# A change to a kernel

A Trainium2 kernel in Tile. Each change is traced through the code before it is run; then its result is given, and at the end why.

## The inputs

From the reference program:

~~~python
D_MODEL = 1024
BATCH = 1
SEQ = 512
DEPTH = 1
GLA_HEADS = 4
GLA_DK = 128
GLA_DV = 256
GLA_RANK = 16
GLA_TAU = 16.0
GLA_CHUNK = 64
MOBA_HEADS = 8
MOBA_DH = 64
MOBA_BLOCK = 256
MOBA_TOPK = 3
MOBA_Q_CHUNK = 16
REL_BUCKETS = 32
REL_MAX_DIST = 128
D_FF = 2816
CONV_W = 3
EPS = 1e-6
N_BRANCHES = 2
NEG_INF = -1e30
GLA_QK_W = GLA_HEADS * GLA_DK
GLA_V_W = GLA_HEADS * GLA_DV
MOBA_W = MOBA_HEADS * MOBA_DH
IN_SPLITS = (GLA_QK_W, GLA_QK_W, GLA_V_W, GLA_V_W, GLA_RANK, MOBA_W, MOBA_W, MOBA_W, N_BRANCHES * D_MODEL)
D_IN = 2 * GLA_QK_W + 2 * GLA_V_W + GLA_RANK + 3 * MOBA_W + N_BRANCHES * D_MODEL
kernel_name = 'gla_moba_gated_hybrid'
_drawn_inputs = setup_inputs
def setup_inputs(seed: int = 0) -> dict:
    key = jax.random.key(seed)
    ks = jax.random.split(key, 16)
    def nrm(k, shape, scale):
        return jax.random.normal(k, shape, jnp.float32) * scale
    return {
        'x': nrm(ks[0], (BATCH, SEQ, D_MODEL), 1.0),
        'rel_bias': nrm(ks[1], (REL_BUCKETS, MOBA_HEADS), 0.5),
        'norm_mix': 1.0 + nrm(ks[2], (DEPTH, D_MODEL), 0.05),
        'w_in': nrm(ks[3], (DEPTH, D_MODEL, D_IN), D_MODEL ** -0.5),
        'w_lr_up': nrm(ks[4], (DEPTH, GLA_RANK, GLA_QK_W), GLA_RANK ** -0.5),
        'b_forget': 1.0 + nrm(ks[5], (DEPTH, GLA_QK_W), 0.5),
        'gla_out_norm': 1.0 + nrm(ks[6], (DEPTH, GLA_V_W), 0.05),
        'w_branch_gla': nrm(ks[7], (DEPTH, GLA_V_W, D_MODEL), GLA_V_W ** -0.5),
        'w_branch_moba': nrm(ks[8], (DEPTH, MOBA_W, D_MODEL), MOBA_W ** -0.5),
        'w_out': nrm(ks[9], (DEPTH, D_MODEL, D_MODEL), D_MODEL ** -0.5),
        'norm_ffn': 1.0 + nrm(ks[10], (DEPTH, D_MODEL), 0.05),
        'w_up': nrm(ks[11], (DEPTH, D_MODEL, 2 * D_FF), D_MODEL ** -0.5),
        'conv_w': nrm(ks[12], (DEPTH, CONV_W, 2 * D_FF), CONV_W ** -0.5),
        'conv_b': nrm(ks[13], (DEPTH, 2 * D_FF), 0.02),
        'w_down': nrm(ks[14], (DEPTH, D_FF, D_MODEL), D_FF ** -0.5),
        'norm_final': 1.0 + nrm(ks[15], (D_MODEL,), 0.05),
    }
def setup_inputs(seed=0):
    import zlib
    import numpy as np
    out = dict(_drawn_inputs(seed))
    spreads = {}
    factors = {'gla_out_norm': 3.16, 'conv_b': 4.025}
    for name, (base, spread) in spreads.items():
        noise = np.random.default_rng([zlib.crc32(name.encode()), seed]).standard_normal(out[name].shape)
        drawn = base * np.exp(spread * noise) if base else spread * noise
        out[name] = jnp.asarray(drawn.astype(out[name].dtype))
    for name, factor in factors.items():
        out[name] = (out[name] * factor).astype(out[name].dtype)
    return out
~~~

## The kernel

This version passes the check below.

~~~python
import math
from contextlib import ExitStack
import concourse.bass as bass
import concourse.masks as masks
import concourse.mybir as mybir
F32 = mybir.dt.float32
F32R = mybir.dt.float32r
I32 = mybir.dt.int32
ACT = mybir.ActivationFunctionType
OP = mybir.AluOpType
P = 128
T = 512
NT = T // P
D = 1024
KD = D // P
GH, DK, DV, RANK = 4, 128, 256, 16
TAU = 16.0
MH, DH = 8, 64
FF = 2816
NF = FF // P
EPS = 1e-6
NEG = -1e30
BUCKETS, MAXDIST = 32, 128
C_QA, C_KA, C_VA, C_RA, C_LR = 0, 512, 1024, 2048, 3072
C_QB, C_KB, C_VB, C_G = 3088, 3600, 4112, 4624
V_GMIX, V_BF, V_GON, V_GFFN, V_CB, V_CW = 0, 8, 12, 20, 28, 72
V_N = V_CW + 3 * 2 * NF
N_U, N_WR, N_WS = 75, 3, 3
AHEAD, N_IDLE, LAST = 2, 14, 3
def hybrid_layer(tc, xT, vecs, rel_bias, onehot, causal, w_qa, w_t, w_lr, w_va, w_vb, w_lr_up,
                 w_gla, w_moba, w_out, w_up, w_down, g_fin, out):
    nc = tc.nc
    with ExitStack() as ctx:
        pool = lambda *a, **k: ctx.enter_context(tc.tile_pool(*a, **k))
        cst = pool(name="cst", bufs=1)
        wp = pool(name="wp", bufs=1)
        up = pool(name="up", bufs=1)
        sp = pool(name="sp", bufs=1)
        ps = pool(name="ps", bufs=1, space=bass.MemoryType.PSUM)
        dr = pool(name="dr", bufs=1, space=bass.MemoryType.DRAM)
        def U(name, dt=F32):
            return up.tile([P, T], dt, name=name, tag="u", bufs=N_U)
        def bank(name):
            return ps.tile([P, T], F32, name=name, tag="bank", bufs=8)
        def small(name, n=4):
            return sp.tile([P, n], F32, name=name, tag=f"small{n}", bufs=16)
        def split(hi, lo, src):
            nc.scalar.activation(hi, src, ACT.Copy)
            nc.vector.tensor_tensor(lo, src, hi.bitcast(F32), OP.subtract)
        def pair(name, src):
            h, l = U(f"{name}_h", F32R), U(f"{name}_l", F32R)
            split(h, l, src)
            return h, l
        def mm3(o, a, b, start, stop):
            (ah, al), (bh, bl) = a, b
            nc.tensor.matmul(o, ah, bh, start=start, stop=False)
            nc.tensor.matmul(o, ah, bl, start=False, stop=False)
            nc.tensor.matmul(o, al, bh, start=False, stop=stop)
        def cut(t, sl):
            return t[0][:, sl], t[1][:, sl]
        jobs = []
        def job(name, src, run, after=None):
            jobs.append([name, src, run, after or []])
        def load(j):
            name, src = jobs[j][:2]
            raw = wp.tile([P, 1024], F32, name=f"{name}_r", tag="wr", bufs=N_WR)
            hi = wp.tile([P, 1024], F32R, name=f"{name}_h", tag="wh", bufs=N_WS)
            lo = wp.tile([P, 1024], F32R, name=f"{name}_l", tag="wl", bufs=N_WS)
            nc.sync.dma_start(raw, src)
            split(hi, lo, raw)
            jobs[j][1] = (hi, lo)
        loaded = 0
        def ahead(n):
            nonlocal loaded
            while loaded < min(n, len(jobs)):
                load(loaded)
                loaded += 1
        def stream():
            for n in range(len(jobs)):
                ahead(n + 1 + AHEAD)
                jobs[n][2](jobs[n][1])
                for step in jobs[n][3]:
                    step()
        zero = cst.tile([P, T], F32R, name="zero")
        nc.vector.memset(zero.bitcast(F32), 0.0)
        idle = bank("idle")
        for _ in range(N_IDLE):
            nc.tensor.matmul(idle, zero[:, 0:P], zero, start=True, stop=True)
        vec = cst.tile([P, V_N], F32, name="vec")
        xraw, wq, hT = [], [], []
        for k in range(KD):
            xr = U(f"xr{k}")
            nc.sync.dma_start(xr, xT[k])
            if k == 0:
                nc.sync.dma_start(vec[:, 0:V_CB], vecs[:, 0:V_CB])
            wr = U(f"wqr{k}")
            nc.sync.dma_start(wr, w_qa[k])
            xraw.append(xr)
            wq.append(wr)
        lr_raw = cst.tile([P, KD, RANK], F32, name="lr_raw")
        nc.sync.dma_start(lr_raw, w_lr)
        wlu = cst.tile([2 * RANK, GH * DK], F32, name="wlu")
        nc.sync.dma_start(wlu, w_lr_up)
        rb = cst.tile([BUCKETS, MH], F32, name="rb")
        nc.gpsimd.dma_start(rb, rel_bias)
        oh = U("oh")
        nc.gpsimd.dma_start(oh[:BUCKETS, : 2 * P], onehot)
        cmask = cst.tile([P, GH, P], I32, name="cmask")
        nc.gpsimd.dma_start(cmask, causal)
        nc.gpsimd.dma_start(vec[:, V_CB:], vecs[:, V_CB:])
        wqs = []
        for k in range(KD):
            g = vec[:, V_GMIX + k : V_GMIX + k + 1]
            h, l = U(f"hh{k}", F32R), U(f"hl{k}", F32R)
            wh, wl = U(f"wqh{k}", F32R), U(f"wql{k}", F32R)
            nc.scalar.activation(h, xraw[k], ACT.Copy, scale=g)
            nc.vector.scalar_tensor_tensor(l, xraw[k], g, h.bitcast(F32), OP.mult, OP.subtract)
            split(wh, wl, wq[k])
            hT.append((h, l))
            wqs.append((wh, wl))
        ident = cst.tile([P, P], F32, name="ident")
        masks.make_identity(nc, ident)
        ones = cst.tile([P, 1], F32, name="ones")
        nc.gpsimd.memset(ones, 1.0)
        mhalf = cst.tile([P, NT], F32, name="mhalf")
        nc.gpsimd.memset(mhalf, -0.5)
        chain = cst.tile([P, T], F32, name="chain")
        nc.gpsimd.memset(chain, 1.0)
        nc.gpsimd.memset(chain[:, 0:T:P], 0.0)
        def rsqrt(name, ss, n, n_cols):
            r = small(name, n_cols)
            nc.vector.tensor_scalar(r, ss, 1.0 / n, EPS, OP.mult, OP.add)
            nc.gpsimd.tensor_tensor(r, r, mhalf[:, :n_cols], OP.pow)
            return r
        def rms_rows(name, sq, row):
            st = bank(f"{name}_st")
            for i in range(NT):
                nc.tensor.matmul(st[:, i : i + 1], sq[:, bass.ts(i, P)], ones, start=True, stop=True)
            col = rsqrt(f"{name}_c", st[:, 0:NT], D, NT)
            b = bank(f"{name}_b")
            for i in range(NT):
                nc.tensor.matmul(b[:, bass.ts(i, P)], col[:, i : i + 1].broadcast_to([P, P]), ident,
                                 start=True, stop=True)
            nc.vector.tensor_copy(row, b)
            return col
        sq = None
        for k in range(KD):
            s = U(f"sq{k}")
            nc.gpsimd.tensor_tensor(s, xraw[k], xraw[k], OP.mult)
            if k == 0:
                sq = s
            else:
                nc.gpsimd.tensor_tensor(sq, sq, s, OP.add)
        qa_ps = [bank(f"qa{m}") for m in range(GH)]
        for k in range(KD):
            for m in range(GH):
                mm3(qa_ps[m], cut(wqs[k], bass.ts(m, P)), hT[k], k == 0, k == KD - 1)
        lr = cst.tile([P, KD, 2 * RANK], F32R, name="lr")
        nc.scalar.activation(lr[:, :, 0:RANK], lr_raw, ACT.Copy)
        nc.vector.tensor_tensor(lr[:, :, RANK:], lr_raw, lr[:, :, 0:RANK].bitcast(F32), OP.subtract)
        lr_ps = bank("lr_ps")
        for k in range(KD):
            nc.tensor.matmul(lr_ps[: 2 * RANK, :], lr[:, k, :], hT[k][0], start=k == 0, stop=False)
            nc.tensor.matmul(lr_ps[: 2 * RANK, :], lr[:, k, :], hT[k][1], start=False, stop=k == KD - 1)
        rrow = cst.tile([P, T], F32, name="rrow")
        rcol = rms_rows("n1", sq, rrow)
        bias_ps = bank("bias_ps")
        nc.tensor.matmul(bias_ps[:MH, : 2 * P], rb, oh[:BUCKETS, : 2 * P], start=True, stop=True)
        FW = 3 * P
        fb = cst.tile([MH, FW], F32, name="fb")
        nc.gpsimd.memset(fb, NEG)
        nc.vector.tensor_copy(fb[:, 0 : 2 * P], bias_ps[:MH, 0 : 2 * P])
        fd = dr.tile([MH, P, FW], F32, name="fd")
        nc.gpsimd.dma_start(fd[:, 0, :], fb)
        for h in range(MH):
            nc.gpsimd.dma_start(fd[h, 1:, :], fd[h, 0:1, :].broadcast_to([P - 1, FW]))
        alr = U("alr")
        nc.vector.tensor_tensor(alr[: 2 * RANK, :], lr_ps[: 2 * RANK, :], rrow[: 2 * RANK, :], OP.mult)
        qa = []
        for m in range(GH):
            q = U(f"qaT{m}")
            nc.vector.scalar_tensor_tensor(q, qa_ps[m], DK ** -0.5, rrow, OP.mult, OP.mult)
            qa.append(q)
        def t_job(name, src, tiles, nk, evac, after=None):
            def run(w):
                o = bank(name)
                for k in range(nk):
                    mm3(o, cut(w, bass.ts(k, P)), tiles[k], k == 0, k == nk - 1)
                evac(o)
            job(name, src, run, after)
        def n_jobs(name, w_src, evac, afters=None):
            n = KD // 2
            os_ = []
            for j in range(n):
                def run(w, j=j):
                    if j == 0:
                        os_.extend(bank(f"{name}{i}") for i in range(NT))
                    for s in range(2):
                        k = 2 * j + s
                        for i in range(NT):
                            mm3(os_[i], cut(hT[k], bass.ts(i, P)), cut(w, bass.ts(s, T)), k == 0, k == KD - 1)
                    if j == n - 1:
                        for i in range(NT):
                            evac(i, os_[i])
                job(f"{name}{j}", w_src[j], run, (afters or {}).get(j))
        qt, kt, qd, ke, dec, ex = {}, {}, {}, {}, {}, {}
        v3 = lambda t: t.rearrange("p (c i) -> p c i", c=NT)
        def decay(h):
            z = bank(f"z{h}")
            nc.tensor.matmul(z, wlu[:, bass.ts(h, P)], alr[: 2 * RANK, :], start=True, stop=True)
            bf = vec[:, V_BF + h : V_BF + h + 1]
            e, m, b = U(f"e{h}"), U(f"m{h}"), U(f"b{h}")
            nc.scalar.activation(e, z, ACT.Abs, bias=bf)
            nc.vector.tensor_scalar(m, z, bf, 0.0, OP.add, OP.min)
            nc.scalar.activation(e, e, ACT.Exp, scale=-1.0)
            nc.scalar.activation(e, e, ACT.Ln, bias=1.0)
            nc.vector.tensor_tensor(m, m, e, OP.subtract)
            nc.vector.tensor_tensor_scan(b, chain, m, 0.0, OP.mult, OP.add)
            b3 = v3(b)
            d1, d2 = U(f"d1{h}"), U(f"d2{h}")
            nc.vector.tensor_tensor(v3(d1), b3, b3[:, :, P // 2 - 1 : P // 2].broadcast_to([P, NT, P]), OP.subtract)
            nc.vector.tensor_tensor(v3(d2), b3[:, :, P - 1 : P].broadcast_to([P, NT, P]), b3, OP.subtract)
            eb, eq = U(f"eb{h}"), U(f"eq{h}")
            nc.scalar.activation(eb, b, ACT.Exp, scale=1.0 / TAU)
            nc.scalar.activation(eq, d1, ACT.Exp, scale=1.0 / TAU)
            nc.scalar.activation(d1, d1, ACT.Exp, scale=-1.0 / TAU)
            nc.scalar.activation(d2, d2, ACT.Exp, scale=1.0 / TAU)
            dc = small(f"dec{h}")
            nc.vector.tensor_copy(dc, eb[:, P - 1 : T : P])
            dec[h] = dc
            nc.vector.tensor_tensor(eq, eq, qa[h], OP.mult)
            nc.vector.tensor_tensor(eb, eb, qa[h], OP.mult)
            qt[h] = eq
            qd[h] = pair(f"qd{h}", eb)
            ex[h] = d1, d2
        kas = {}
        def ka_evac(h):
            def f(o):
                kas[h] = U(f"kaT{h}")
                nc.vector.tensor_tensor(kas[h], o, rrow, OP.mult)
            return f
        def keys(h):
            d1, d2 = ex[h]
            nc.vector.tensor_tensor(d1, d1, kas[h], OP.mult)
            nc.vector.tensor_tensor(d2, d2, kas[h], OP.mult)
            kt[h], ke[h] = d1, d2
        va = {}
        def va_evac(half):
            def f(i, o):
                h, l = U(f"vah{half}{i}", F32R), U(f"val{half}{i}", F32R)
                r = rcol[:, i : i + 1]
                nc.scalar.activation(h, o, ACT.Copy, scale=r)
                nc.vector.scalar_tensor_tensor(l, o, r, h.bitcast(F32), OP.mult, OP.subtract)
                va[half, i] = (h, l)
            return f
        S = {}
        o_n, at, kes = {}, {}, {}
        def gla_a(c):
            tc_ = bass.ts(c, P)
            a_ps = bank(f"a_ps{c}")
            for h in range(GH):
                nc.tensor.matmul(a_ps[:, bass.ts(h, P)], kt[h][:, tc_], qt[h][:, tc_], start=True, stop=True)
            a = U(f"a{c}")
            nc.gpsimd.memset(a, 0.0)
            nc.vector.copy_predicated(a, cmask.rearrange("p h i -> p (h i)"), a_ps)
            at[c] = pair(f"at{c}", a)
            if c < NT - 1:
                ke_ps = bank(f"ke_ps{c}")
                for h in range(GH):
                    nc.tensor.transpose(ke_ps[:, bass.ts(h, P)], ke[h][:, tc_], ident)
                kes[c] = pair(f"ke{c}", ke_ps)
        def gla_b(c):
            tc_ = bass.ts(c, P)
            val = lambda h: cut(va[h // 2, c], bass.ts(h % 2, DV))
            if c < NT - 1:
                s_ps = [bank(f"s_ps{c}{i}") for i in range(2)]
                for h in range(GH):
                    mm3(s_ps[h // 2][:, bass.ts(h % 2, DV)], cut(kes[c], bass.ts(h, P)), val(h), True, True)
                for i in range(2):
                    s = U(f"s{c}{i}")
                    if c == 0:
                        nc.vector.tensor_copy(s, s_ps[i])
                    else:
                        for hh in range(2):
                            w_ = bass.ts(hh, DV)
                            nc.vector.scalar_tensor_tensor(s[:, w_], S[c, i][0][:, w_], dec[2 * i + hh][:, c : c + 1],
                                                           s_ps[i][:, w_], OP.mult, OP.add)
                    S[c + 1, i] = (s, pair(f"s{c}{i}", s))
            o_ps = [bank(f"o_ps{c}{i}") for i in range(2)]
            for h in range(GH):
                o = o_ps[h // 2][:, bass.ts(h % 2, DV)]
                mm3(o, cut(at[c], bass.ts(h, P)), val(h), True, c == 0)
                if c > 0:
                    mm3(o, cut(qd[h], tc_), cut(S[c, h // 2][1], bass.ts(h % 2, DV)), False, True)
            ss = small(f"ss{c}")
            for h in range(GH):
                junk = sp.tile([P, DV], F32, name=f"junk{c}{h}", tag="junk", bufs=2)
                nc.scalar.activation(junk, o_ps[h // 2][:, bass.ts(h % 2, DV)], ACT.Square, accum_out=ss[:, h : h + 1])
            r = rsqrt(f"ro{c}", ss, DV, GH)
            for i in range(2):
                n_ = U(f"on{c}{i}")
                for hh in range(2):
                    nc.vector.tensor_scalar(n_[:, bass.ts(hh, DV)], o_ps[i][:, bass.ts(hh, DV)],
                                            r[:, 2 * i + hh : 2 * i + hh + 1], None, OP.mult)
                o_n[c, i] = n_
        def rows(o, n, scale, name):
            t = U(name)
            for half in range(2):
                nc.vector.scalar_tensor_tensor(t[bass.ts(half, DH), :], o[bass.ts(n, DH), :], scale,
                                               rrow[bass.ts(n, DH), :], OP.mult, OP.mult)
            return t
        qs, ks, vb = {}, {}, {}
        def qb_evac(p):
            def f(o):
                for n in range(2):
                    d = rows(o, n, DH ** -0.5, f"qb2{p}{n}")
                    q = U(f"qs{p}{n}", F32R)
                    nc.scalar.activation(q, d, ACT.Copy)
                    nc.vector.tensor_tensor(q[DH:, :], d[DH:, :], q[DH:, :].bitcast(F32), OP.subtract)
                    qs[2 * p + n] = q
            return f
        def kb_evac(p):
            def f(o):
                for n in range(2):
                    ks[2 * p + n] = pair(f"kb{p}{n}", rows(o, n, 1.0, f"kb2{p}{n}"))
            return f
        def vb_evac(i, o):
            r = rcol[:, i : i + 1]
            for g in range(2):
                t = U(f"vb{g}{i}", F32R)
                t4 = t.rearrange("p (h s d) -> p h s d", h=4, s=2)
                o3 = o[:, bass.ts(g, 4 * DH)].rearrange("p (h d) -> p h d", h=4)
                nc.scalar.activation(t4[:, :, 0, :], o3, ACT.Copy, scale=r)
                nc.vector.scalar_tensor_tensor(t4[:, :, 1, :], o3, r, t4[:, :, 0, :].bitcast(F32), OP.mult, OP.subtract)
                vb[g, i] = t
        lg, pt, ob, biases = {}, {}, {}, {}
        def bias_load(h):
            bias = U(f"bias{h}")
            nc.gpsimd.dma_start(bias[:, 2 * P :], bass.AP(tensor=fd.tensor, offset=fd.offset + h * P * FW + P - 1,
                                                          ap=[[FW - 1, P], [1, 2 * P]]))
            nc.gpsimd.tensor_copy(bias[:, : 2 * P], bias[:, 2 * P : 2 * P + 1].broadcast_to([P, 2 * P]))
            biases[h] = bias
        def att_a(h):
            mx, sm = small(f"mx{h}"), small(f"sm{h}")
            rows_ = []
            for i in range(NT):
                w_ = P * (i + 1)
                l_ps = bank(f"l_ps{h}{i}")
                q = qs[h][:, bass.ts(i, P)]
                nc.tensor.matmul(l_ps[:, :w_], q, ks[h][0][:, :w_], start=True, stop=False)
                nc.tensor.matmul(l_ps[:, :w_], q, ks[h][1][:, :w_], start=False, stop=True)
                l = U(f"lg{h}{i}")
                nc.vector.tensor_tensor_reduce(l[:, :w_], l_ps[:, :w_], biases[h][:, T - w_:], 1.0, -3e38,
                                               OP.add, OP.max, mx[:, i : i + 1])
                rows_.append(l)
            nc.vector.tensor_scalar(mx, mx, -1.0, None, OP.mult)
            for i in range(NT):
                w_ = P * (i + 1)
                nc.scalar.activation(rows_[i][:, :w_], rows_[i][:, :w_], ACT.Exp, bias=mx[:, i : i + 1],
                                     accum_out=sm[:, i : i + 1])
            nc.vector.reciprocal(sm, sm)
            for i in range(NT):
                w_ = P * (i + 1)
                nc.vector.tensor_scalar(rows_[i][:, :w_], rows_[i][:, :w_], sm[:, i : i + 1], None, OP.mult)
            lg[h] = rows_
        def att_b(h):
            pt[h] = []
            for j in range(NT):
                w_ = T - P * j
                p_ps = bank(f"p_ps{h}{j}")
                for i in range(j, NT):
                    nc.tensor.transpose(p_ps[:, bass.ts(i - j, P)], lg[h][i][:, bass.ts(j, P)], ident)
                ph, pl = U(f"ph{h}{j}", F32R), U(f"pl{h}{j}", F32R)
                split(ph[:, :w_], pl[:, :w_], p_ps[:, :w_])
                pt[h].append((ph[:, :w_], pl[:, :w_]))
        def att_c(h):
            if h % 2 == 0:
                ob[h // 2] = U(f"obh{h // 2}", F32R), U(f"obl{h // 2}", F32R)
            o = bank(f"ob_ps{h}")
            for j in range(NT):
                v = vb[h // 4, j][:, bass.ts(h % 4, P)]
                for s in range(2):
                    nc.tensor.matmul(o[:, P * j :], v, pt[h][j][s], start=j == 0 and s == 0, stop=j == NT - 1 and s == 1)
            lo = U(f"obx{h}")
            sl = bass.ts(h % 2, DH)
            oh_, ol_ = ob[h // 2]
            nc.scalar.activation(lo[sl, :], o[DH:, :], ACT.Copy)
            nc.vector.tensor_tensor(lo[sl, :], o[:DH, :], lo[sl, :], OP.add)
            split(oh_[sl, :], ol_[sl, :], lo[sl, :])
        ras, gts, oa = {}, {}, {}
        def row_evac(d, m, name):
            def f(o):
                d[m] = U(f"{name}{m}")
                nc.vector.tensor_tensor(d[m], o, rrow, OP.mult)
            return f
        def oa_fin(m):
            s = U(f"sg{m}")
            nc.scalar.activation(s, ras[m], ACT.Sigmoid)
            nc.vector.scalar_tensor_tensor(s, ras[m], vec[:, V_GON + m : V_GON + m + 1], s, OP.mult, OP.mult)
            t_ps = bank(f"oaT{m}")
            w_ = bass.ts(m % 4, P)
            for c in range(NT):
                nc.tensor.transpose(t_ps[:, bass.ts(c, P)], o_n[c, m // 4][:, w_], ident)
            nc.vector.tensor_tensor(s, t_ps, s, OP.mult)
            oa[m] = pair(f"oa{m}", s)
        mix, h2T, x2T, x2 = {}, {}, {}, {}
        NM = MH * DH // P
        def bb_job(mm, after=None):
            def run(w):
                for s in range(2):
                    m = 2 * mm + s
                    o = bank(f"bb{m}")
                    for k in range(NM):
                        mm3(o, cut(w, bass.ts(s * NM + k, P)), ob[k], k == 0, k == NM - 1)
                    g = gts[KD + m]
                    nc.scalar.activation(g, g, ACT.Sigmoid)
                    nc.vector.tensor_tensor(g, o, g, OP.mult)
            job(f"bb{mm}", w_moba[mm], run, after)
        def ba_evac(m):
            def f(o):
                g = gts[m]
                nc.scalar.activation(g, g, ACT.Sigmoid)
                nc.vector.tensor_tensor(g, o, g, OP.mult)
                nc.vector.tensor_tensor(g, g, gts[KD + m], OP.add)
                mix[m] = pair(f"mix{m}", g)
            return f
        sq2 = {}
        def x_load(m):
            x2T[m] = U(f"x2T{m}")
            nc.sync.dma_start(x2T[m], xT[m])
        def out_evac(m):
            def f(o):
                t = x2T[m]
                nc.vector.tensor_tensor(t, o, t, OP.add)
                g = vec[:, V_GFFN + m : V_GFFN + m + 1]
                h, l = U(f"h2h{m}", F32R), U(f"h2l{m}", F32R)
                nc.scalar.activation(h, t, ACT.Copy, scale=g)
                nc.vector.scalar_tensor_tensor(l, t, g, h.bitcast(F32), OP.mult, OP.subtract)
                h2T[m] = (h, l)
                s = U(f"sq2{m}")
                nc.scalar.activation(s, t, ACT.Square)
                if m == 0:
                    sq2[0] = s
                else:
                    nc.gpsimd.tensor_tensor(sq2[0], sq2[0], s, OP.add)
            return f
        row2 = cst.tile([P, T], F32, name="row2")
        def x2_back(i, half):
            t_ps = bank(f"x2_ps{i}{half}")
            for q in range(4):
                nc.tensor.transpose(t_ps[:, bass.ts(q, P)], x2T[4 * half + q][:, bass.ts(i, P)], ident)
            x2[i, half] = U(f"x2{i}{half}")
            nc.scalar.activation(x2[i, half], t_ps, ACT.Copy)
        ys, gT = {}, {}
        def up_evac(f, half):
            def run(o):
                e = half * NF + f
                y, u = U(f"y{half}_{f}"), U(f"u{half}_{f}")
                w_ = lambda j: vec[:, V_CW + 3 * e + j : V_CW + 3 * e + j + 1]
                nc.vector.tensor_tensor(u, o, row2, OP.mult)
                nc.scalar.activation(y, u, ACT.Identity, scale=w_(2), bias=vec[:, V_CB + e : V_CB + e + 1])
                nc.vector.scalar_tensor_tensor(y[:, 1:], u[:, : T - 1], w_(1), y[:, 1:], OP.mult, OP.add)
                nc.vector.scalar_tensor_tensor(y[:, 2:], u[:, : T - 2], w_(0), y[:, 2:], OP.mult, OP.add)
                ys[half] = y
                if half:
                    a, b = ys[0], ys[1]
                    nc.scalar.activation(a, a, ACT.Silu)
                    nc.vector.tensor_tensor(a, a, b, OP.mult)
                    gT[f] = pair(f"g{f}", a)
            return run
        fo, wd = {}, {}
        gf = []
        def down_mm(f, i, half):
            mm3(fo[i, half], cut(gT[f], bass.ts(i, P)), cut(wd[f], bass.ts(half, T)), f == 0, f == NF - 1)
        def down_job(f):
            def run(w):
                if f == 0:
                    fo.update({(i, half): bank(f"fo{i}{half}") for i in range(NT) for half in range(2)})
                    for half in range(2):
                        t = U(f"gf{half}")
                        nc.sync.dma_start(t, g_fin[bass.ts(half, T)].partition_broadcast(P))
                        gf.append(t)
                wd[f] = w
                if f < NF - LAST:
                    for i in range(NT):
                        for half in range(2):
                            down_mm(f, i, half)
                if f == NF - 1:
                    for i in range(NT):
                        final(i)
            job(f"wd{f}", w_down[f], run)
        def final(i):
            s3 = small(f"s3{i}")
            for half in range(2):
                for f in range(NF - LAST, NF):
                    down_mm(f, i, half)
                r = x2[i, half]
                nc.vector.tensor_tensor(r, fo[i, half], r, OP.add)
                j_ = U(f"jf{i}{half}")
                nc.scalar.activation(j_, r, ACT.Square, accum_out=s3[:, half : half + 1])
            nc.vector.tensor_tensor(s3[:, 2:3], s3[:, 0:1], s3[:, 1:2], OP.add)
            r3 = rsqrt(f"r3{i}", s3[:, 2:3], D, 1)
            for half in range(2):
                r = x2[i, half]
                nc.vector.scalar_tensor_tensor(r, r, r3, gf[half], OP.mult, OP.mult)
                nc.sync.dma_start(out[bass.ts(i, P), bass.ts(half, T)], r)
        do = lambda f, *a: (lambda: f(*a))
        for h in range(GH):
            t_job(f"ka{h}", w_t[h], hT, KD, ka_evac(h), [do(decay, h), do(keys, h)])
        for half in range(2):
            n_jobs(f"va{half}", w_va[half], va_evac(half))
        gla = [[do(gla_a, 0)], [do(gla_b, 0), do(gla_a, 1)], [do(gla_b, 1), do(gla_a, 2)],
               [do(gla_b, 2), do(gla_a, 3)], [do(gla_b, 3)], [], [], []]
        for p in range(MH // 2):
            t_job(f"qb{p}", w_t[4 + p], hT, KD, qb_evac(p), gla[2 * p])
            t_job(f"kb{p}", w_t[8 + p], hT, KD, kb_evac(p), gla[2 * p + 1])
        n_jobs("vb", w_vb, vb_evac, {1: [do(bias_load, 0)], 2: [do(bias_load, 1)]})
        slots = [[] for _ in range(3 * KD + 4)]
        for h in range(MH):
            a = (h * 5) // 2
            slots[a].append(do(att_a, h))
            slots[a + 2].append(do(att_b, h))
            slots[a + 3].append(do(att_c, h))
            if h + 2 < MH:
                slots[a].append(do(bias_load, h + 2))
        for m in range(KD):
            slots[20 + m // 2].append(do(oa_fin, m))
        for m in range(KD):
            t_job(f"ra{m}", w_t[12 + m], hT, KD, row_evac(ras, m, "ra"), slots[m])
        for m in range(2 * KD):
            t_job(f"g{m}", w_t[20 + m], hT, KD, row_evac(gts, m, "gt"), slots[KD + m])
        for mm in range(KD // 2):
            bb_job(mm, [])
        for m in range(KD):
            t_job(f"ba{m}", w_gla[m], oa, KD, ba_evac(m), [do(x_load, m)])
        for m in range(KD):
            t_job(f"xo{m}", w_out[m], mix, KD, out_evac(m))
        jobs[-1][3].append(lambda: rms_rows("n2", sq2[0], row2))
        for f in range(NF):
            t_job(f"ua{f}", w_up[f], h2T, KD, up_evac(f, 0), [do(x2_back, f // 2, f % 2)] if f < 2 * NT else None)
            t_job(f"ub{f}", w_up[NF + f], h2T, KD, up_evac(f, 1))
        for f in range(NF):
            down_job(f)
        stream()
def _constants():
    import numpy as np
    d = np.arange(2 * P - 1, -1, -1)
    exact = BUCKETS // 2
    large = exact + (np.log(np.maximum(d, 1).astype(np.float32) / exact) / math.log(MAXDIST / exact)
                     * (BUCKETS - exact)).astype(np.int32)
    bucket = np.where(d < exact, d, np.minimum(large, BUCKETS - 1))
    onehot = (np.arange(BUCKETS)[:, None] == bucket[None, :]).astype(np.float32)
    causal = np.broadcast_to((np.arange(P)[:, None] <= np.arange(P)[None, :])[:, None, :], (P, GH, P))
    return onehot, np.ascontiguousarray(causal.astype(np.int32))
def _layout(i):
    import numpy as np
    i = {k: np.asarray(v) for k, v in i.items()}
    w_in = i["w_in"][0]
    def cols(w):
        k, m = w.shape
        return w.reshape(k // P, P, m // P, P).transpose(2, 1, 0, 3).reshape(m // P, P, k)
    def rows(w):
        k, m = w.shape
        return w.reshape(k // (2 * P), 2, P, m).transpose(0, 2, 1, 3).reshape(k // (2 * P), P, 2 * m)
    def vec(v):
        return v.reshape(-1, P).T
    onehot, causal = _constants()
    x = i["x"][0]
    seg = lambda a, n: w_in[:, a : a + n]
    w_t = np.concatenate([cols(seg(C_KA, 512)), cols(seg(C_QB, 512)), cols(seg(C_KB, 512)), cols(seg(C_RA, 1024)),
                          cols(seg(C_G, 2048))], axis=0)
    cw = i["conv_w"][0].reshape(3, 2 * NF, P).transpose(2, 1, 0).reshape(P, 2 * NF * 3)
    vecs = np.concatenate([vec(i["norm_mix"][0]), vec(i["b_forget"][0]), vec(i["gla_out_norm"][0]),
                           vec(i["norm_ffn"][0]), vec(i["conv_b"][0]), cw], axis=1)
    arrays = dict(
        xT=x.T.reshape(KD, P, T),
        vecs=vecs,
        rel_bias=i["rel_bias"],
        onehot=onehot,
        causal=causal,
        w_qa=seg(C_QA, 512).reshape(KD, P, 512),
        w_t=w_t,
        w_lr=seg(C_LR, RANK).reshape(KD, P, RANK).transpose(1, 0, 2),
        w_va=np.stack([rows(seg(C_VA, 512)), rows(seg(C_VA + 512, 512))]),
        w_vb=rows(seg(C_VB, 512)),
        w_lr_up=np.concatenate([i["w_lr_up"][0]] * 2, axis=0),
        w_gla=cols(i["w_branch_gla"][0]),
        w_moba=cols(i["w_branch_moba"][0]).reshape(KD // 2, 2, P, MH * DH).transpose(0, 2, 1, 3),
        w_out=cols(i["w_out"][0]),
        w_up=cols(i["w_up"][0]),
        w_down=i["w_down"][0].reshape(NF, P, D),
        g_fin=i["norm_final"],
    )
    return {k: np.ascontiguousarray(v) for k, v in arrays.items()}
def kernel(**inputs):
    import numpy as np
    import concourse.bacc as bacc
    import concourse.tile as tile
    from concourse.bass_utils import run_bass_kernel_spmd
    nc = bacc.Bacc("TRN2", target_bir_lowering=False, num_devices=1)
    arrays = _layout(inputs)
    aps = [nc.dram_tensor(k, v.shape, mybir.dt.from_np(v.dtype), kind="ExternalInput").ap() for k, v in arrays.items()]
    out = nc.dram_tensor("out", (T, D), F32, kind="ExternalOutput").ap()
    with tile.TileContext(nc) as tc:
        hybrid_layer(tc, *aps, out)
    r = run_bass_kernel_spmd(nc, [arrays], core_ids=[0])
    return r.results[0]["out"].reshape(1, T, D)
~~~

## The check

Each version is built for the chip and then run in the instruction-level simulator with its race detector on. The run must end, and the outputs must be finite and agree with the reference within bounds. A version can fail by a data race, a semaphore race, a deadlock, NaN or inf, wrong values, a read of memory that it has not written, or a refusal by the build. The simulator fills memory that was never written with NaN and refuses most reads of bytes that still belong to an earlier tile. Tile gives a tile its slot at its first write; tiles of one tag take their slots in the order in which the code first writes them, while other ready work may be reordered; a deadlock over slots is found when the kernel is built. The race detector takes semaphore waits and drains, with what follows from them, as order. Queue order serves between TensorE's matmuls and transposes, except in the row-tile case below; on another engine it does not order a compute instruction's write after an earlier compute instruction's read, whatever the distance. It also counts as data races, when nothing orders them, two engines on one PSUM bank and 32-partition quadrant, reads included; two matmuls from different row tiles of one tiling mode into one bank and quadrant; and two Pool instructions in which different Q7 cores both read or both write the same 16 partitions, the cores being counted from each operand's start partition. A wait on an engine's compute instruction covers its earlier compute instructions. Most reads of SBUF or PSUM bytes last written under another tensor's name are refused, padding included.

## Change 1, to the kernel above

~~~diff
--- before.py
+++ after.py
@@ -5,6 +5,7 @@
 import concourse.mybir as mybir
 F32 = mybir.dt.float32
 F32R = mybir.dt.float32r
+BF16 = mybir.dt.bfloat16
 I32 = mybir.dt.int32
 ACT = mybir.ActivationFunctionType
 OP = mybir.AluOpType
@@ -26,8 +27,8 @@
 V_GMIX, V_BF, V_GON, V_GFFN, V_CB, V_CW = 0, 8, 12, 20, 28, 72
 V_N = V_CW + 3 * 2 * NF
 N_U, N_WR, N_WS = 75, 3, 3
-AHEAD, N_IDLE, LAST = 2, 14, 3
-def hybrid_layer(tc, xT, vecs, rel_bias, onehot, causal, w_qa, w_t, w_lr, w_va, w_vb, w_lr_up,
+AHEAD, N_IDLE, LAST, GLA_STEP = 2, 9, 3, 2
+def hybrid_layer(tc, xT, vecs, rel_bias, onehot, w_qa, w_t, w_lr, w_va, w_vb, w_lr_up,
                  w_gla, w_moba, w_out, w_up, w_down, g_fin, out):
     nc = tc.nc
     with ExitStack() as ctx:
@@ -81,19 +82,19 @@
                 jobs[n][2](jobs[n][1])
                 for step in jobs[n][3]:
                     step()
-        zero = cst.tile([P, T], F32R, name="zero")
-        nc.vector.memset(zero.bitcast(F32), 0.0)
+        zero = cst.tile([P, T], BF16, name="zero")
+        nc.vector.memset(zero, 0.0)
         idle = bank("idle")
         for _ in range(N_IDLE):
             nc.tensor.matmul(idle, zero[:, 0:P], zero, start=True, stop=True)
+        warm = small("warm")
+        nc.scalar.activation(warm, zero[:, 0:NT], ACT.Exp)
         vec = cst.tile([P, V_N], F32, name="vec")
         xraw, wq, hT = [], [], []
+        nc.sync.dma_start(vec[:, 0:V_CB], vecs[:, 0:V_CB])
         for k in range(KD):
-            xr = U(f"xr{k}")
+            xr, wr = U(f"xr{k}"), U(f"wqr{k}")
             nc.sync.dma_start(xr, xT[k])
-            if k == 0:
-                nc.sync.dma_start(vec[:, 0:V_CB], vecs[:, 0:V_CB])
-            wr = U(f"wqr{k}")
             nc.sync.dma_start(wr, w_qa[k])
             xraw.append(xr)
             wq.append(wr)
@@ -101,13 +102,6 @@
         nc.sync.dma_start(lr_raw, w_lr)
         wlu = cst.tile([2 * RANK, GH * DK], F32, name="wlu")
         nc.sync.dma_start(wlu, w_lr_up)
-        rb = cst.tile([BUCKETS, MH], F32, name="rb")
-        nc.gpsimd.dma_start(rb, rel_bias)
-        oh = U("oh")
-        nc.gpsimd.dma_start(oh[:BUCKETS, : 2 * P], onehot)
-        cmask = cst.tile([P, GH, P], I32, name="cmask")
-        nc.gpsimd.dma_start(cmask, causal)
-        nc.gpsimd.dma_start(vec[:, V_CB:], vecs[:, V_CB:])
         wqs = []
         for k in range(KD):
             g = vec[:, V_GMIX + k : V_GMIX + k + 1]
@@ -127,22 +121,26 @@
         chain = cst.tile([P, T], F32, name="chain")
         nc.gpsimd.memset(chain, 1.0)
         nc.gpsimd.memset(chain[:, 0:T:P], 0.0)
+        causal = cst.tile([P, GH, P], F32, name="causal")
+        nc.gpsimd.memset(causal, 1.0)
+        nc.gpsimd.affine_select(causal, causal, pattern=[[0, GH], [1, P]], compare_op=OP.is_ge, fill=0.0, base=0,
+                                channel_multiplier=-1)
         def rsqrt(name, ss, n, n_cols):
             r = small(name, n_cols)
             nc.vector.tensor_scalar(r, ss, 1.0 / n, EPS, OP.mult, OP.add)
             nc.gpsimd.tensor_tensor(r, r, mhalf[:, :n_cols], OP.pow)
             return r
-        def rms_rows(name, sq, row):
+        def rms_col(name, sq):
             st = bank(f"{name}_st")
             for i in range(NT):
                 nc.tensor.matmul(st[:, i : i + 1], sq[:, bass.ts(i, P)], ones, start=True, stop=True)
-            col = rsqrt(f"{name}_c", st[:, 0:NT], D, NT)
+            return rsqrt(f"{name}_c", st[:, 0:NT], D, NT)
+        def rms_row(name, col, row):
             b = bank(f"{name}_b")
             for i in range(NT):
                 nc.tensor.matmul(b[:, bass.ts(i, P)], col[:, i : i + 1].broadcast_to([P, P]), ident,
                                  start=True, stop=True)
             nc.vector.tensor_copy(row, b)
-            return col
         sq = None
         for k in range(KD):
             s = U(f"sq{k}")
@@ -163,24 +161,30 @@
             nc.tensor.matmul(lr_ps[: 2 * RANK, :], lr[:, k, :], hT[k][0], start=k == 0, stop=False)
             nc.tensor.matmul(lr_ps[: 2 * RANK, :], lr[:, k, :], hT[k][1], start=False, stop=k == KD - 1)
         rrow = cst.tile([P, T], F32, name="rrow")
-        rcol = rms_rows("n1", sq, rrow)
-        bias_ps = bank("bias_ps")
-        nc.tensor.matmul(bias_ps[:MH, : 2 * P], rb, oh[:BUCKETS, : 2 * P], start=True, stop=True)
+        rcol = rms_col("n1", sq)
+        alr = U("alr")
+        qa = {}
+        def norm_row():
+            rms_row("n1", rcol, rrow)
+            nc.vector.tensor_tensor(alr[: 2 * RANK, :], lr_ps[: 2 * RANK, :], rrow[: 2 * RANK, :], OP.mult)
+            for m in range(GH):
+                qa[m] = U(f"qaT{m}")
+                nc.vector.scalar_tensor_tensor(qa[m], qa_ps[m], DK ** -0.5, rrow, OP.mult, OP.mult)
         FW = 3 * P
-        fb = cst.tile([MH, FW], F32, name="fb")
-        nc.gpsimd.memset(fb, NEG)
-        nc.vector.tensor_copy(fb[:, 0 : 2 * P], bias_ps[:MH, 0 : 2 * P])
         fd = dr.tile([MH, P, FW], F32, name="fd")
-        nc.gpsimd.dma_start(fd[:, 0, :], fb)
-        for h in range(MH):
-            nc.gpsimd.dma_start(fd[h, 1:, :], fd[h, 0:1, :].broadcast_to([P - 1, FW]))
-        alr = U("alr")
-        nc.vector.tensor_tensor(alr[: 2 * RANK, :], lr_ps[: 2 * RANK, :], rrow[: 2 * RANK, :], OP.mult)
-        qa = []
-        for m in range(GH):
-            q = U(f"qaT{m}")
-            nc.vector.scalar_tensor_tensor(q, qa_ps[m], DK ** -0.5, rrow, OP.mult, OP.mult)
-            qa.append(q)
+        def bias_spread():
+            rb = cst.tile([BUCKETS, MH], F32, name="rb")
+            nc.gpsimd.dma_start(rb, rel_bias)
+            oh = U("oh")
+            nc.gpsimd.dma_start(oh[:BUCKETS, : 2 * P], onehot)
+            bias_ps = bank("bias_ps")
+            nc.tensor.matmul(bias_ps[:MH, : 2 * P], rb, oh[:BUCKETS, : 2 * P], start=True, stop=True)
+            fb = cst.tile([MH, FW], F32, name="fb")
+            nc.gpsimd.memset(fb, NEG)
+            nc.vector.tensor_copy(fb[:, 0 : 2 * P], bias_ps[:MH, 0 : 2 * P])
+            nc.gpsimd.dma_start(fd[:, 0, :], fb)
+            for h in range(MH):
+                nc.gpsimd.dma_start(fd[h, 1:, :], fd[h, 0:1, :].broadcast_to([P - 1, FW]))
         def t_job(name, src, tiles, nk, evac, after=None):
             def run(w):
                 o = bank(name)
@@ -236,6 +240,8 @@
         kas = {}
         def ka_evac(h):
             def f(o):
+                if h == 0:
+                    norm_row()
                 kas[h] = U(f"kaT{h}")
                 nc.vector.tensor_tensor(kas[h], o, rrow, OP.mult)
             return f
@@ -262,7 +268,7 @@
                 nc.tensor.matmul(a_ps[:, bass.ts(h, P)], kt[h][:, tc_], qt[h][:, tc_], start=True, stop=True)
             a = U(f"a{c}")
             nc.gpsimd.memset(a, 0.0)
-            nc.vector.copy_predicated(a, cmask.rearrange("p h i -> p (h i)"), a_ps)
+            nc.vector.copy_predicated(a, causal.rearrange("p h i -> p (h i)").bitcast(I32), a_ps)
             at[c] = pair(f"at{c}", a)
             if c < NT - 1:
                 ke_ps = bank(f"ke_ps{c}")
@@ -342,17 +348,17 @@
             biases[h] = bias
         def att_a(h):
             mx, sm = small(f"mx{h}"), small(f"sm{h}")
-            rows_ = []
-            for i in range(NT):
+            b3, b20, b1 = bank(f"l3_{h}"), bank(f"l20_{h}"), bank(f"l1_{h}")
+            rows_ = {}
+            for i, l_ps in ((3, b3), (2, b20[:, P:]), (0, b20[:, :P]), (1, b1)):
                 w_ = P * (i + 1)
-                l_ps = bank(f"l_ps{h}{i}")
                 q = qs[h][:, bass.ts(i, P)]
                 nc.tensor.matmul(l_ps[:, :w_], q, ks[h][0][:, :w_], start=True, stop=False)
                 nc.tensor.matmul(l_ps[:, :w_], q, ks[h][1][:, :w_], start=False, stop=True)
                 l = U(f"lg{h}{i}")
                 nc.vector.tensor_tensor_reduce(l[:, :w_], l_ps[:, :w_], biases[h][:, T - w_:], 1.0, -3e38,
                                                OP.add, OP.max, mx[:, i : i + 1])
-                rows_.append(l)
+                rows_[i] = l
             nc.vector.tensor_scalar(mx, mx, -1.0, None, OP.mult)
             for i in range(NT):
                 w_ = P * (i + 1)
@@ -451,23 +457,32 @@
                 nc.tensor.transpose(t_ps[:, bass.ts(q, P)], x2T[4 * half + q][:, bass.ts(i, P)], ident)
             x2[i, half] = U(f"x2{i}{half}")
             nc.scalar.activation(x2[i, half], t_ps, ACT.Copy)
-        ys, gT = {}, {}
+        ys, gT, first = {}, {}, {}
         def up_evac(f, half):
             def run(o):
-                e = half * NF + f
-                y, u = U(f"y{half}_{f}"), U(f"u{half}_{f}")
-                w_ = lambda j: vec[:, V_CW + 3 * e + j : V_CW + 3 * e + j + 1]
-                nc.vector.tensor_tensor(u, o, row2, OP.mult)
-                nc.scalar.activation(y, u, ACT.Identity, scale=w_(2), bias=vec[:, V_CB + e : V_CB + e + 1])
-                nc.vector.scalar_tensor_tensor(y[:, 1:], u[:, : T - 1], w_(1), y[:, 1:], OP.mult, OP.add)
-                nc.vector.scalar_tensor_tensor(y[:, 2:], u[:, : T - 2], w_(0), y[:, 2:], OP.mult, OP.add)
-                ys[half] = y
-                if half:
-                    a, b = ys[0], ys[1]
-                    nc.scalar.activation(a, a, ACT.Silu)
-                    nc.vector.tensor_tensor(a, a, b, OP.mult)
-                    gT[f] = pair(f"g{f}", a)
+                if f == 0 and half == 0:
+                    first["col"] = rms_col("n2", sq2[0])
+                    first["o"] = o
+                    return
+                if f == 0:
+                    rms_row("n2", first["col"], row2)
+                    up_tile(f, 0, first["o"])
+                up_tile(f, half, o)
             return run
+        def up_tile(f, half, o):
+            e = half * NF + f
+            y, u = U(f"y{half}_{f}"), U(f"u{half}_{f}")
+            w_ = lambda j: vec[:, V_CW + 3 * e + j : V_CW + 3 * e + j + 1]
+            nc.vector.tensor_tensor(u, o, row2, OP.mult)
+            nc.scalar.activation(y, u, ACT.Identity, scale=w_(2), bias=vec[:, V_CB + e : V_CB + e + 1])
+            nc.vector.scalar_tensor_tensor(y[:, 1:], u[:, : T - 1], w_(1), y[:, 1:], OP.mult, OP.add)
+            nc.vector.scalar_tensor_tensor(y[:, 2:], u[:, : T - 2], w_(0), y[:, 2:], OP.mult, OP.add)
+            ys[half] = y
+            if half:
+                a, b = ys[0], ys[1]
+                nc.scalar.activation(a, a, ACT.Silu)
+                nc.vector.tensor_tensor(a, a, b, OP.mult)
+                gT[f] = pair(f"g{f}", a)
         fo, wd = {}, {}
         gf = []
         def down_mm(f, i, half):
@@ -509,12 +524,17 @@
             t_job(f"ka{h}", w_t[h], hT, KD, ka_evac(h), [do(decay, h), do(keys, h)])
         for half in range(2):
             n_jobs(f"va{half}", w_va[half], va_evac(half))
-        gla = [[do(gla_a, 0)], [do(gla_b, 0), do(gla_a, 1)], [do(gla_b, 1), do(gla_a, 2)],
-               [do(gla_b, 2), do(gla_a, 3)], [do(gla_b, 3)], [], [], []]
+        gla = [[] for _ in range(12)]
+        for c in range(NT):
+            gla[GLA_STEP * c].append(do(gla_a, c))
+            gla[GLA_STEP * c + 1].append(do(gla_b, c))
+        gla[3].append(bias_spread)
+        gla[9].append(do(bias_load, 0))
+        gla[10].append(do(bias_load, 1))
         for p in range(MH // 2):
             t_job(f"qb{p}", w_t[4 + p], hT, KD, qb_evac(p), gla[2 * p])
             t_job(f"kb{p}", w_t[8 + p], hT, KD, kb_evac(p), gla[2 * p + 1])
-        n_jobs("vb", w_vb, vb_evac, {1: [do(bias_load, 0)], 2: [do(bias_load, 1)]})
+        n_jobs("vb", w_vb, vb_evac, {j: gla[8 + j] for j in range(NT)})
         slots = [[] for _ in range(3 * KD + 4)]
         for h in range(MH):
             a = (h * 5) // 2
@@ -535,23 +555,20 @@
             t_job(f"ba{m}", w_gla[m], oa, KD, ba_evac(m), [do(x_load, m)])
         for m in range(KD):
             t_job(f"xo{m}", w_out[m], mix, KD, out_evac(m))
-        jobs[-1][3].append(lambda: rms_rows("n2", sq2[0], row2))
         for f in range(NF):
             t_job(f"ua{f}", w_up[f], h2T, KD, up_evac(f, 0), [do(x2_back, f // 2, f % 2)] if f < 2 * NT else None)
             t_job(f"ub{f}", w_up[NF + f], h2T, KD, up_evac(f, 1))
         for f in range(NF):
             down_job(f)
         stream()
-def _constants():
+def _onehot():
     import numpy as np
     d = np.arange(2 * P - 1, -1, -1)
     exact = BUCKETS // 2
     large = exact + (np.log(np.maximum(d, 1).astype(np.float32) / exact) / math.log(MAXDIST / exact)
                      * (BUCKETS - exact)).astype(np.int32)
     bucket = np.where(d < exact, d, np.minimum(large, BUCKETS - 1))
-    onehot = (np.arange(BUCKETS)[:, None] == bucket[None, :]).astype(np.float32)
-    causal = np.broadcast_to((np.arange(P)[:, None] <= np.arange(P)[None, :])[:, None, :], (P, GH, P))
-    return onehot, np.ascontiguousarray(causal.astype(np.int32))
+    return (np.arange(BUCKETS)[:, None] == bucket[None, :]).astype(np.float32)
 def _layout(i):
     import numpy as np
     i = {k: np.asarray(v) for k, v in i.items()}
@@ -564,7 +581,7 @@
         return w.reshape(k // (2 * P), 2, P, m).transpose(0, 2, 1, 3).reshape(k // (2 * P), P, 2 * m)
     def vec(v):
         return v.reshape(-1, P).T
-    onehot, causal = _constants()
+    onehot = _onehot()
     x = i["x"][0]
     seg = lambda a, n: w_in[:, a : a + n]
     w_t = np.concatenate([cols(seg(C_KA, 512)), cols(seg(C_QB, 512)), cols(seg(C_KB, 512)), cols(seg(C_RA, 1024)),
@@ -577,7 +594,6 @@
         vecs=vecs,
         rel_bias=i["rel_bias"],
         onehot=onehot,
-        causal=causal,
         w_qa=seg(C_QA, 512).reshape(KD, P, 512),
         w_t=w_t,
         w_lr=seg(C_LR, RANK).reshape(KD, P, RANK).transpose(1, 0, 2),
@@ -601,7 +617,7 @@
     arrays = _layout(inputs)
     aps = [nc.dram_tensor(k, v.shape, mybir.dt.from_np(v.dtype), kind="ExternalInput").ap() for k, v in arrays.items()]
     out = nc.dram_tensor("out", (T, D), F32, kind="ExternalOutput").ap()
-    with tile.TileContext(nc) as tc:
+    with tile.TileContext(nc, schedule_with_timeline_sim=True) as tc:
         hybrid_layer(tc, *aps, out)
     r = run_bass_kernel_spmd(nc, [arrays], core_ids=[0])
     return r.results[0]["out"].reshape(1, T, D)
~~~

### Trace

1. Inventory, in diff order.
   - Adds `BF16`. `N_IDLE` goes from 14 to 9, `GLA_STEP = 2` is new, and the `causal` argument is dropped.
   - `zero` becomes bf16. `warm = small("warm")` is a new [128,4] tile of tag small4, written by an Exp.
   - The load of `vec[:, 0:V_CB]` moves ahead of the x loop.
   - A block of gpsimd loads goes: `rb`, `oh`, `cmask` and `vec[:, V_CB:]`.
   - `causal` is built on chip by memset and `affine_select` as fp32.
   - `rms_rows` splits into `rms_col` and `rms_row`. `norm_row` runs inside `ka_evac(0)`, and `qa` becomes a dict.
   - `bias_spread` gathers the rel-bias work, including the loads of `rb` and `oh`.
   - `copy_predicated` takes the bitcast mask.
   - `att_a` uses banks `b3`, `b20`, `b1` in place of four.
   - `up_evac` defers the first tile, and `up_tile` is new.
   - The GLA schedule spreads over 12 slots, and the bias loads move into vb jobs.
   - The n2 norm step after the last xo job goes. Host `causal` goes. `schedule_with_timeline_sim=True` is added.

2. Arguments. `arrays` yields xT, vecs, rel_bias, onehot, w_qa, w_t, and so on. The signature now reads `rel_bias, onehot, w_qa`. Both lost `causal`, so the positions agree.

3. Warm-up. `nc.vector.memset(zero, 0.0)` writes all 512 bf16 columns. The matmuls read bf16 on both sides and write fp32 PSUM, which TensorE may do. `warm` reads `zero[:, 0:4]` after that memset, and the tile dependency orders it. Nobody reads `warm`, so it only holds a slot briefly.

4. Mask. The `affine_select` value is 0*h + i - p, kept where it is at least 0, else 0.0. Row p=0 keeps every i, row 64 keeps i from 64 to 127, and row 127 keeps i=127 only. The removed host mask was p <= i, the same set. The bits of 1.0 as int32 are nonzero and those of 0.0 are zero, so the predicate agrees. All operands are in SBUF, which suits Pool.

5. Banks at the start. Is there a slot cycle now that `qa_ps` lives into job ka0? First writes run idle, qa0..3, lr_ps, n1_st, ka0, n1_b. At n1_b the live ones are qa0..3 (4), lr_ps (1) and ka0 (1), with n1_st perhaps finishing. With n1_b that makes at most 8, and idle is free after its last matmul. `norm_row` then releases lr_ps and the qa banks before `decay(0)` needs z0. No cycle arises. The new `rms_row` reads `rcol`, which is written earlier in code.

6. U slots under the wider GLA schedule, limit 75.
   - Before qb0: hT 16, qt 4, kt 4, ke 4, qd 8, va 16, so 52.
   - qb0 adds 2 and gla_a(0) adds at and kes (4), giving 58. kb0 adds 4, giving 62.
   - gla_b(0): kes is released after s_ps (60), two states of three tiles come (66), then at (2) and va of chunk 0 (4) go and o_n (2) comes, giving 62.
   - qb1 gives 64, gla_a(1) 68, kb1 72 with a transient of 73.
   - gla_b(1): kes goes (70). The first new s makes 71, old s goes (70), its pair makes 72. The second makes 73, then 72, then 74. Then S pairs 4, at 2 and va 4 leave, and o_n brings it to 66.
   - `bias_spread` briefly adds `oh`: 67.
   - qb2 68, gla_a(2) with ke's four released 68, kb2 72, gla_b(2) peaks at 74 again and ends at 66.
   - gla_a(3) frees qt and kt (8), and gla_b(3) frees qd, va and the last states.
   The peak is 74 of 75, so the schedule fits by a single slot.

7. `bias_spread`. `rb` and `oh[:32, :256]` are written by their DMAs before the matmul reads them. `fb` and `fd` are written before `bias_load(0)` in slot 9, since the spread sits in slot 3. `fd[h, 1:, :]` reads row 0 after the DMA that writes it, tracked through the tile `fd`.

8. Attention banks. `b20[:, P:]` is 384 columns for i=2 with w_ = 384, and `b20[:, :P]` is 128 for i=0. Could the `start=True` of i=0 spoil the group of i=2? The Trainium skill says a first matmul clears written-bits over the whole bank, not data. The i=2 group ended two matmuls earlier, so no further accumulation depends on those bits. The vector read of i=2 and the i=0 matmul share a bank, and Tile orders same-bank accesses of two engines. `rows_` becomes a dict with keys 0..3, and later uses index by i.

9. n2 norm. For ua0, `first["col"] = rms_col("n2", sq2[0])` and the bank is kept. On ub0, `rms_row` writes `row2`, then `up_tile(0, 0, ...)` and `up_tile(0, 1, o)` run. Banks live are ua0, ub0, n2_b and x2_ps at most, which is within 8. `row2` is written before either read.

10. The removed load. The old line was `nc.gpsimd.dma_start(vec[:, V_CB:], vecs[:, V_CB:])`. V_CB is 28 and V_N is 72 + 3*44 = 204, so it filled columns 28..203, namely conv bias and conv weights. Does another line now write them? The remaining writer is `nc.sync.dma_start(vec[:, 0:V_CB], vecs[:, 0:V_CB])`, columns 0..27. `bias_spread` loads `rb` and `oh` only, and no job, `norm_row` or `up_tile` writes `vec`.

11. Readers of columns 28..203. In `up_tile(0, 0)`, e = 0: `bias=vec[:, V_CB + e : V_CB + e + 1]` reads column 28 and `w_(2)` reads column 74. A middle tile, f=10 half=1, has e = 32 and reads columns 60 and 168..170. The last, e = 43, reads 71 and 201..203. All are unwritten bytes of `vec`, a tile in a one-buffer pool with its own storage. The simulator holds NaN there. The readers of columns 0..27 (V_GMIX, V_BF, V_GON, V_GFFN) are still covered.

12. Weighing. The missing load is certain on every schedule and is met when the first convolution tile runs. Its root is a read of memory never written. Nothing traced earlier stops the build: the slot peak is 74 of 75 and the banks fit. The forecast is a failure on the unwritten part of `vec`.

Verdict before the run: it reads memory that it has not written, or goes out of bounds (chance of passing: 3 in 100).

### Result

The version read memory that it had not written, or went out of bounds.

~~~text
RuntimeError: Attempt to read data for sbuf tensor vec_86 (id: 8) accessed memory that's uninitialized
~~~

## Trying a fix

Steps 10 and 11 found this fault: the message's uninitialized sbuf tensor `vec_86` is the tile `vec`, whose columns 28..203 lost their only writer. A repair must load them before the convolution; `bias_spread` suits, since it already holds the other deferred gpsimd loads.

~~~diff
--- before.py
+++ after.py
@@ -176,4 +176,5 @@
             rb = cst.tile([BUCKETS, MH], F32, name="rb")
             nc.gpsimd.dma_start(rb, rel_bias)
+            nc.gpsimd.dma_start(vec[:, V_CB:], vecs[:, V_CB:])
             oh = U("oh")
             nc.gpsimd.dma_start(oh[:BUCKETS, : 2 * P], onehot)
~~~

The load fills columns 28..203 in slot 3, long before `up_tile` reads them, and Tile makes those readers wait for it. It touches none of columns 0..27 and takes no new tile, so the U peak stays at 74 of 75. The remaining risk is a fault hidden so far in code past the first convolution, or numbers spoiled by the new bank sharing; both look unlikely. Chance of passing: 88 in 100.

The patched version passed the check.

The run confirms that the unwritten part of `vec` was the only fault the check could meet: the slots, banks and mask of the change pass with it (the patched version was not run on a chip). The patch cures the fault, since the real values reach `up_tile`. It gives up no part of the change. The load's old place before `wqs = []` would also do, at the price of putting one early gpsimd load back.

## Why change 1 failed

The rule comes from the check: most reads of memory that the version has not written are refused, as the activation's and the vector instructions' reads of `vec` here would be. It goes by the bytes read, so the load of the first 28 columns does not serve the other 176. Before the change the deleted gpsimd load wrote those 176 ahead of every reader.

A chip would be harmed (not run): the code shows conv bias and conv weights taken from whatever bytes SBUF held, so results would be wrong.

The trace in hindsight. The forecast was right, by the right cause. Steps 10 and 11 decided it, and their column numbers recount correctly.

Step 1, "the bias loads move into vb jobs": false. The old code already ran `bias_load(0)` and `bias_load(1)` after vb1 and vb2, and `gla[9]` and `gla[10]` are those same places; the GLA steps themselves fill slots 0 to 7 of the 12.

Step 6, "gla_b(2) peaks at 74 again and ends at 66": false. `S[3, i][0]` is not read after its pair is made, so the peak is 73 and the end 64. The overall peak of 74 stands, from gla_b(1).

Step 8, "ended two matmuls earlier": false. The last i=2 matmul comes directly before the i=0 start.

Step 9, "ua0, ub0, n2_b and x2_ps at most": the list omits `n2_st`, live beside ua0; 8 banks still suffice.

The patched version passes with the rest unchanged, so slots, banks and mask hold under this check.

To carry over. When a change removes a block of loads and re-issues some elsewhere, match every removed load whose bytes are still read to a remaining writer, by column range where a tile is filled by two partial loads. Then check the readers of each range left without a writer.
